# A change to a kernel

A Trainium2 kernel in Tile. Each change is traced through the code before it is run; then its result is given, and at the end why.

## The inputs

From the reference program:

~~~python
D_MODEL = 1024
BATCH = 1
SEQ = 256
DEPTH = 2
D_PLE = 256
D_POOL = 512
D_CONV = D_MODEL - D_POOL
POOL_WINDOWS = (2, 4, 8, 16)
N_POOL_GROUPS = len(POOL_WINDOWS)
POOL_GROUP_DIM = D_POOL // N_POOL_GROUPS
CONV_WIDTH = 31
D_IN_PROJ = D_POOL + 2 * D_CONV
D_FF_DENSE = 2816
N_EXPERTS = 8
TOP_K = 2
D_FF_EXPERT = 3584
N_DENSE = (DEPTH + 1) // 2
N_MOE = DEPTH // 2
DEEPNORM_ALPHA = (2.0 * DEPTH) ** 0.25
DEEPNORM_BETA = (8.0 * DEPTH) ** -0.25
LN_EPS = 1e-5
kernel_name = "hybrid_pool_conformer_moe_deepnorm"
_drawn_inputs = setup_inputs
def setup_inputs(seed: int = 0) -> dict:
    key = jax.random.key(seed)
    ks = iter(jax.random.split(key, 32))
    f32 = jnp.float32
    def nrm(shape, scale):
        return jax.random.normal(next(ks), shape, f32) * scale
    def gain(shape):
        return 1.0 + nrm(shape, 0.02)
    L = DEPTH
    return {
        "x": nrm((BATCH, SEQ, D_MODEL), 1.0),
        "p": nrm((DEPTH, BATCH, SEQ, D_PLE), 1.0),
        "w_in": nrm((L, D_MODEL, D_IN_PROJ), D_MODEL ** -0.5),
        "pool_w": nrm((L, N_POOL_GROUPS, POOL_GROUP_DIM, POOL_GROUP_DIM), POOL_GROUP_DIM ** -0.5),
        "pool_scale": gain((L, D_POOL)),
        "conv_w": nrm((L, CONV_WIDTH, D_CONV), CONV_WIDTH ** -0.5),
        "conv_b": nrm((L, D_CONV), 0.02),
        "conv_ln_g": gain((L, D_CONV)),
        "conv_ln_b": nrm((L, D_CONV), 0.02),
        "conv_pw": nrm((L, D_CONV, D_CONV), D_CONV ** -0.5),
        "w_out": nrm((L, D_MODEL, D_MODEL), DEEPNORM_BETA * D_MODEL ** -0.5),
        "ln1_g": gain((L, D_MODEL)),
        "ln1_b": nrm((L, D_MODEL), 0.02),
        "dense_w1": nrm((N_DENSE, D_MODEL, D_FF_DENSE), D_MODEL ** -0.5),
        "dense_w3": nrm((N_DENSE, D_MODEL, D_FF_DENSE), D_MODEL ** -0.5),
        "dense_w2": nrm((N_DENSE, D_FF_DENSE, D_MODEL), DEEPNORM_BETA * D_FF_DENSE ** -0.5),
        "router_w": nrm((N_MOE, D_MODEL, N_EXPERTS), D_MODEL ** -0.5),
        "exp_w1": nrm((N_MOE, N_EXPERTS, D_MODEL, D_FF_EXPERT), D_MODEL ** -0.5),
        "exp_w3": nrm((N_MOE, N_EXPERTS, D_MODEL, D_FF_EXPERT), D_MODEL ** -0.5),
        "exp_w2": nrm((N_MOE, N_EXPERTS, D_FF_EXPERT, D_MODEL), DEEPNORM_BETA * D_FF_EXPERT ** -0.5),
        "ln2_g": gain((L, D_MODEL)),
        "ln2_b": nrm((L, D_MODEL), 0.02),
        "ple_gate_w": nrm((L, D_MODEL, D_MODEL), D_MODEL ** -0.5),
        "ple_w": nrm((L, D_PLE, D_MODEL), DEEPNORM_BETA * D_PLE ** -0.5),
    }
def setup_inputs(seed=0):
    import zlib
    import numpy as np
    out = dict(_drawn_inputs(seed))
    spreads = {}
    factors = {'pool_scale': 7.327, 'conv_b': 5.899, 'conv_ln_g': 7.109, 'conv_ln_b': 8.0}
    for name, (base, spread) in spreads.items():
        noise = np.random.default_rng([zlib.crc32(name.encode()), seed]).standard_normal(out[name].shape)
        drawn = base * np.exp(spread * noise) if base else spread * noise
        out[name] = __import__('jax').numpy.asarray(drawn.astype(out[name].dtype))
    for name, factor in factors.items():
        out[name] = (out[name] * factor).astype(out[name].dtype)
    return out
~~~

## The kernel

This version passes the check below. Parts that the changes do not touch are left out, as marked.

~~~python
from contextlib import ExitStack
import numpy as np
import concourse.bass as bass
import concourse.tile as tile
from concourse import mybir
from concourse._compat import with_exitstack
F32 = mybir.dt.float32
F32R = mybir.dt.float32r
I32 = mybir.dt.int32
AF = mybir.ActivationFunctionType
ALU = mybir.AluOpType
AX = mybir.AxisListType
PSUM = bass.MemoryType.PSUM
P = 128
D = 1024
S = 256
L = 2
KD = D // P
NPOOL = 512
NCONV = 512
TAPS = 31
NG = 4
POOL_WINDOWS = (2, 4, 8, 16)
DFF = 2816
DFE = 3584
NE = 8
FE = DFE // 512
ALPHA = (2.0 * L) ** 0.25
EPS = 1e-5
DENSE_CHUNKS = [(c * 512, min(512, DFF - c * 512)) for c in range((DFF + 511) // 512)]
ND = len(DENSE_CHUNKS)
SLOTS = 14
HL_PRE, HL_MOE = 10, 5
DIRECT = ("plw", "wo0", "pw", "ple")
DT = 20
V_CW, V_CB, V_PS = 0, 124, 128
NV = 132
C_ID, C_LT, C_ONE, C_IOTA, C_TIE = 0, 128, 256, 384, 512
NC_ = C_TIE + 64
class Weights:
    def __init__(self, nc, pool):
        self.nc, self.pool = nc, pool
        self.items, self.loads, self.names = [], [], {}
        self.loaded = self.made = 0
        self.hl, self.cap = HL_PRE, 0
    def add(self, name, src, k, n):
        direct = name[:-1] in DIRECT
        m = k if direct else 1024 // n
        for j in range(0, k, m):
            self.names.setdefault(name, []).append(len(self.items))
            self.items.append(dict(load=len(self.loads), at=j * n, k=m, n=n, direct=direct, done=False))
        self.loads.append((src, k * n))
    def slot(self, n, dt=F32):
        return self.pool.tile([P, 2048], dt, tag="w", name="w")[:, :n]
    def load(self, upto, pieces=1):
        while self.loaded < min(upto, len(self.loads)):
            src, n = self.loads[self.loaded]
            t = self.slot(n)
            for i in range(pieces):
                s = slice(i * n // pieces, (i + 1) * n // pieces)
                self.nc.sync.dma_start(t[:, s], src[:, s])
            self.loads[self.loaded] = t
            self.loaded += 1
    def live(self, direct):
        return sum(1 for it in self.items[:self.made] if it["direct"] == direct and not it["done"])
    def advance(self, least, rest=None):
        nc = self.nc
        rest = rest or nc.vector
        while self.made < len(self.items):
            it = self.items[self.made]
            if self.made > least and (self.made >= self.cap or not it["direct"] and self.live(False) >= self.hl):
                break
            assert it["direct"] or self.live(False) < self.hl
            self.load(it["load"] + 1)
            k, n, w = it["k"], it["n"], self.loads[it["load"]]
            w = w[:, it["at"]:it["at"] + k * n]
            v = lambda t: t.rearrange("p (k n) -> p k n", k=k)
            if it["direct"]:
                it["F"] = v(w)
            else:
                t = self.slot(2048, F32R)
                h, l = t[:, :k * n], t[:, 1024:1024 + k * n]
                nc.scalar.copy(h, w)
                rest.tensor_tensor(l, w, h.bitcast(F32), op=ALU.subtract)
                it["H"], it["L"] = v(h), v(l)
            self.made += 1
        nxt = self.items[self.made]["load"] if self.made < len(self.items) else len(self.loads)
        self.load(nxt + SLOTS - self.hl - self.live(True))
    def prepare(self, name, parts=None, rest=None):
        ids = self.names[name]
        self.advance(ids[len(ids) - 1 if parts is None else parts - 1], rest)
    def get(self, i):
        self.advance(i)
        return self.items[i]
    def one(self, name):
        return self.names[name][0], self.get(self.names[name][0])["F"]
    def done(self, i):
        self.items[i]["done"] = True
class Split:
    def __init__(self, h, l, f=None):
        self.h, self.l, self.f = h, l, f
    def __getitem__(self, key):
        return Split(*(None if t is None else t[key] for t in (self.h, self.l, self.f)))
@with_exitstack
def trunk(ctx: ExitStack, tc: tile.TileContext, a: dict, out: bass.AP):
    nc = tc.nc
    cp = ctx.enter_context(tc.tile_pool(name="cp", bufs=1))
    wp = ctx.enter_context(tc.tile_pool(name="wp", bufs=SLOTS))
    ap = ctx.enter_context(tc.tile_pool(name="ap", bufs=1))
    sm = ctx.enter_context(tc.tile_pool(name="sm", bufs=2))
    pacc = ctx.enter_context(tc.tile_pool(name="pacc", bufs=4, space=PSUM))
    pmm = ctx.enter_context(tc.tile_pool(name="pmm", bufs=4, space=PSUM))
    def acc(name):
        return pacc.tile([P, 512], F32, tag="acc", name=name)
    def mmt(name):
        return pmm.tile([P, 512], F32, tag="mm", name=name)
    def tl(tag, shape, dt=F32):
        return ap.tile([P] + shape, dt, tag=tag, name=tag)
    W = Weights(nc, wp)
    for l in range(L):
        for b in range(2):
            W.add(f"wg{b}{l}", a["w_gv"][l, 0, b], KD, 256)
            W.add(f"wv{b}{l}", a["w_gv"][l, 1, b], KD, 256)
        for k in range(2):
            W.add(f"wu{l}", a["w_u"][l, :, k * 2048:(k + 1) * 2048], 4, 512)
        W.add(f"plw{l}", a["w_small"][l, :, 2048:2560], 4, P)
        for c in range(2):
            W.add(f"wo0{l}", a["w_out"][l, c, :, 0:2048], 4, 512)
        for c in range(2):
            W.add(f"ple{l}", a["ple_w"][l, c], 2, 512)
        W.add(f"pw{l}", a["w_small"][l, :, 0:2048], 4, 512)
        for c in range(2):
            W.add(f"wo1{l}", a["w_out"][l, c, :, 2048:4096], 4, 512)
        def up_items(tag, w1, w3, nf):
            for t, src in (("w1", w1), ("w3", w3)):
                for b in range(0, KD * nf, 2048):
                    W.add(f"{t}{tag}", src[:, b:b + 2048], 2048 // nf, nf)
        def down_items(tag, w2, nf):
            for b in range(0, nf // P * D, 2048):
                W.add(f"w2{tag}", w2[:, b:b + 2048], 2, D)
        if l % 2 == 0:
            units = [(f"d{c}", a["dense_w1"][c], a["dense_w3"][c], a["dense_w2"][c], nf)
                     for c, (f0, nf) in enumerate(DENSE_CHUNKS)]
        else:
            units = [(f"e{e}_{c}", a["exp_w1"][e, c], a["exp_w3"][e, c], a["exp_w2"][e, c], 512)
                     for e in range(NE) for c in range(FE)]
        for i, (tag, w1, w3, w2, nf) in enumerate(units):
            up_items(tag, w1, w3, nf)
            if i:
                down_items(units[i - 1][0], units[i - 1][3], units[i - 1][4])
        down_items(units[-1][0], units[-1][3], units[-1][4])
        for c in range(2):
            for b in range(2):
                W.add(f"gate{c}{l}", a["ple_gate_w"][l, c, :, b * 2048:(b + 1) * 2048], 4, 512)
    def half(t, h):
        return t[:, :, h * P:(h + 1) * P]
    xF = tl("xF", [2, KD, P])
    nc.sync.dma_start(xF[:, 0], a["xT"][0])
    W.load(1, 2)
    nc.sync.dma_start(xF[:, 1], a["xT"][1])
    W.load(2, 2)
    con = cp.tile([P, NC_], F32, name="con")
    nc.sync.dma_start(con, a["con"])
    vec = cp.tile([P, L, NV], F32, name="vec")
    nc.sync.dma_start(vec, a["vec"])
    W.load(6)
    xr = [tl(f"xr{h}", [D]) for h in range(2)]
    ident = con[:, C_ID:C_ID + P]
    ltri = con[:, C_LT:C_LT + P]
    ones = con[:, C_ONE:C_ONE + P]
    iota = con[:, C_IOTA:C_IOTA + P]
    tie = con[:, C_TIE:C_TIE + 64].rearrange("p (e f) -> p e f", e=NE)
    neghalf = cp.tile([P, 1], F32, name="neghalf")
    nc.vector.memset(neghalf, -0.5)
    dummy = cp.tile([P, 1], F32, name="dummy")
    def table(func):
        nc.scalar.activation(dummy, neghalf, func)
    def split_into(dst, src):
        nc.scalar.copy(dst.h, src)
        nc.vector.tensor_sub(dst.l, src, dst.h.bitcast(F32))
        if dst.f is not None:
            nc.scalar.copy(dst.f, src)
    def new_xT(f=None):
        return [Split(tl(f"xH{h}", [KD, P], F32R), tl(f"xL{h}", [KD, P], F32R), None if f is None else f[:, h])
                for h in range(2)]
    def bank(t, n):
        return t[:, :n * P].rearrange("p (i t) -> p i t", i=n)
    def transposes(src, n):
        t = mmt("tr")
        for i in range(n):
            nc.tensor.transpose(t[:, i * P:(i + 1) * P], src[:, i * P:(i + 1) * P], ident)
        return bank(t, n)
    def to_xT(dst, src, c):
        split_into(dst[:, 4 * c:4 * c + 4, :], transposes(src[:, c * 512:(c + 1) * 512], 4))
    def mm(ps, x, it, cols, start, stop):
        if it["direct"]:
            nc.tensor.matmul(ps, x.f, it["F"][cols], start=start, stop=stop)
        else:
            wh, wl = it["H"][cols], it["L"][cols]
            nc.tensor.matmul(ps, x.h, wh, start=start, stop=False)
            nc.tensor.matmul(ps, x.h, wl, start=False, stop=False)
            nc.tensor.matmul(ps, x.l, wh, start=False, stop=stop)
    ALL = slice(None)
    def proj(ids, ps, x, k0=0, first=True, last=True, free=False):
        at = k0
        for n, i in enumerate(ids):
            it = W.get(i)
            for j in range(it["k"]):
                mm(ps[:, :it["n"]], x[:, at, :], it, (ALL, j), first and n == 0 and j == 0,
                   last and n == len(ids) - 1 and j == it["k"] - 1)
                at += 1
            if free:
                W.done(i)
    def both(name, pss, xs):
        ids = W.names[name]
        at = 0
        for n, i in enumerate(ids):
            for ps, x in zip(pss, xs):
                proj([i], ps, x, at, n == 0, n == len(ids) - 1, x is xs[-1])
            at += W.items[i]["k"]
    def norm_scalars(srcs):
        st = sm.tile([P, 2, 6], F32, tag="st", name="st")
        for i, s_ in enumerate(srcs):
            nc.vector.bn_stats(st[:, i], s_)
        mv = sm.tile([P, 2], F32, tag="mv", name="mv")
        nc.vector.bn_aggr(mv, st[:, :len(srcs)].rearrange("p a b -> p (a b)"))
        ve = sm.tile([P, 1], F32, tag="ve", name="ve")
        nc.vector.tensor_scalar_add(ve, mv[:, 1:2], EPS)
        rs = sm.tile([P, 1], F32, tag="rs", name="rs")
        nc.gpsimd.tensor_tensor(rs, ve, neghalf, op=ALU.pow)
        return mv[:, 0:1], rs
    def gains(l, name, n, tag, q=nc.gpsimd):
        r = []
        for s in "gb":
            t = tl(f"{tag}{s}", [n])
            q.dma_start(t, a[f"{name}_{s}"][l:l + 1, :].to_broadcast([P, n]))
            r.append(t)
        return r
    def norm_begin(x, psums):
        cs = [x[:, c * 512:(c + 1) * 512] for c in range(2)]
        if psums is not None:
            for c in range(2):
                nc.vector.scalar_tensor_tensor(cs[c], cs[c], ALPHA, psums[c], op0=ALU.mult, op1=ALU.add)
        return norm_scalars(cs)
    def norm_apply(gb, x, scalars, c):
        cs = slice(c * 512, (c + 1) * 512)
        mu, rs = scalars
        nc.vector.scalar_tensor_tensor(x[:, cs], x[:, cs], mu, gb[0][:, cs], op0=ALU.subtract, op1=ALU.mult)
        nc.vector.scalar_tensor_tensor(x[:, cs], x[:, cs], rs, gb[1][:, cs], op0=ALU.mult, op1=ALU.add)
    def norm(gb, x, psums):
        sc = norm_begin(x, psums)
        for c in range(2):
            norm_apply(gb, x, sc, c)
    def embedding(l, ple, pT, c, h):
        i = W.names[f"ple{l}"][c]
        w = W.get(i)["F"]
        ps = mmt("ps_ple")
        for k in range(2):
            nc.tensor.matmul(ps, pT[:, k, h * P:(h + 1) * P], w[:, k, :], start=k == 0, stop=k == 1)
        if h:
            W.done(i)
        return lambda: nc.scalar.copy(ple[h][:, c * 512:(c + 1) * 512], ps)
    def mixer(l, xT, xr, late):
# ... lines 264 to 274 left out
        pT = tl("pT", [2, S])
# ... lines 276 to 301 left out
        def taps(b, lo=0, hi=DT):
            n = TAPS - DT
            for t in range(lo, hi):
                for i in range(2):
                    tap(b, i, t)
                for u_ in range(t * n // DT, (t + 1) * n // DT):
                    for i in range(2):
                        tap(b, i, DT + u_)
            if hi == DT:
                for i in range(2):
                    nc.vector.tensor_add(yc[:, 2 * b + i], yc[:, 2 * b + i], part[b][:, i])
        def gate(b, h):
            pg = acc("ps_g")
            proj(W.names[f"wg{b}{l}"], pg, xT[h], free=h == 1)
            nc.scalar.activation(vb[b][h], pg[:, :256], AF.Sigmoid)
        def value(b, h):
            pv = acc("ps_v")
            proj(W.names[f"wv{b}{l}"], pv, xT[h], free=h == 1)
            return lambda: nc.vector.tensor_mul(vb[b][h], pv[:, :256], vb[b][h])
        def turn(b, h):
            nc.scalar.copy(vT[b][:, :, 32 + h * P:32 + (h + 1) * P], transposes(vb[b][h], 2))
# ... lines 323 to 343 left out
        ps = [acc("ps_u") for h in range(2)]
# ... lines 345 to 355 left out
        for g in range(NG):
            m = mw[g // 2][:, g % 2]
            ps = mmt("ps_d")
            nc.tensor.matmul(ps[:, :S], u[0][:, g * P:(g + 1) * P], m[:, 0:S], start=True, stop=False)
            nc.tensor.matmul(ps[:, P:S], u[1][:, g * P:(g + 1) * P], m[:, S:S + P], start=False, stop=True)
            nc.scalar.copy(catP[:, g, :], ps[:, :S])
        taps(1, 4, 8)
        for g in range(NG):
            ps = mmt("ps_y")
            nc.tensor.matmul(ps[:, :S], plw[:, g, :], catP[:, g, :], start=True, stop=True)
            nc.scalar.activation(catP[:, g, :], ps[:, :S], AF.Copy, scale=vec[:, l, V_PS + g:V_PS + g + 1])
        W.done(i)
        taps(1, 8)
        gb = gains(l, "ln1", D, "n")
        W.prepare(f"wo1{l}")
        mix = [[acc("ps_o") for c in range(2)] for h in range(2)]
        for c in range(2):
            i = W.names[f"wo0{l}"][c]
            for h in range(2):
                proj([i], mix[h][c], Split(None, None, half(catP, h)), last=False)
            W.done(i)
        ple = [tl(f"ple{h}", [D]) for h in range(2)]
        ts = []
        for h in range(2):
            t = mmt("ps_t")
            for ct in range(4):
                nc.tensor.transpose(t[:, ct * P:(ct + 1) * P], yc[:, ct, h * P:(h + 1) * P], ident)
            ts.append(t)
        catC = [Split(tl(f"gH{h}", [4, P], F32R), tl(f"gL{h}", [4, P], F32R)) for h in range(2)]
        sT, copies = [], []
        for h in range(2):
            copies.append(embedding(l, ple, pT, 0, h))
            mu, rs = norm_scalars([ts[h]])
            nc.vector.scalar_tensor_tensor(v[h], ts[h], mu, cgb[0], op0=ALU.subtract, op1=ALU.mult)
            nc.vector.scalar_tensor_tensor(v[h], v[h], rs, cgb[1], op0=ALU.mult, op1=ALU.add)
            nc.scalar.activation(v[h], v[h], AF.Silu)
            sT.append(tl(f"g{h}", [4, P]))
            nc.scalar.copy(sT[h], transposes(v[h], 4))
        ipw, pw = W.one(f"pw{l}")
        for f in copies:
            f()
        for h in range(2):
            ps = mmt("ps_pw")
            for m in range(4):
                for k in range(4):
                    nc.tensor.matmul(ps[:, m * P:(m + 1) * P], pw[:, k, m * P:(m + 1) * P], sT[h][:, k],
                                     start=k == 0, stop=k == 3)
            split_into(catC[h], bank(ps, 4))
        W.done(ipw)
        if l % 2 == 0:
            W.prepare("w1d0")
        def project(h):
            for c in range(2):
                proj(W.names[f"wo1{l}"][2 * c:2 * c + 2], mix[h][c], catC[h], first=False, free=h == 1)
        return gb, mix, project, ple, pT
    def silu(p1, nf, h):
        s_ = tl(f"s{h}", [512])
        nc.scalar.activation(s_[:, :nf], p1[:, :nf], AF.Silu)
        return s_
    def glu(s_, p3, nf, h, gate=None):
        g = tl(f"g{h}", [512])
        if gate is None:
            nc.vector.tensor_mul(g[:, :nf], p3[:, :nf], s_[:, :nf])
        else:
            nc.vector.scalar_tensor_tensor(g[:, :nf], p3[:, :nf], gate, s_[:, :nf], op0=ALU.mult, op1=ALU.mult)
        return g
    def hidden(g, nf, h):
        n = nf // P
        gT = Split(tl(f"gH{h}", [4, P], F32R), tl(f"gL{h}", [4, P], F32R))
        split_into(gT[:, :n, :], transposes(g, n))
        return gT
    def down(ids, accs, gT, first, last, free):
        for n, i in enumerate(ids):
            it = W.get(i)
            for c in range(2):
                mm(accs[c], gT[:, n, :], it, (ALL, 0, slice(c * 512, (c + 1) * 512)),
                   first and n == 0, last and n == len(ids) - 1)
            if free:
                W.done(i)
    def dense(l, xr, gb1, mix, project, ple, pT):
        xT = new_xT()
        project(0)
# ... lines 438 to 442 left out
        sc = norm_begin(xr[1], mix[1])
        copies = [embedding(l, ple, pT, 1, h) for h in range(2)]
        gs, prev = [None] * 2, [None] * 2
# ... lines 446 to 462 left out
        gb = gains(l, "ln2", D, "n")
        accs = [[acc("f") for _ in range(2)] for _ in range(2)]
        W.cap = W.names["w2d%d" % (ND - 1)][-1] + 1
# ... lines 466 to 481 left out
        gT = [None] * 2
# ... lines 483 to 491 left out
        xT2 = new_xT()
        for c in range(2):
            to_xT(xT2[0], xr[0], c)
        sc = norm_begin(xr[1], accs[1])
        for c in range(2):
            norm_apply(gb, xr[1], sc, c)
        def late():
            for c in range(2):
                to_xT(xT2[1], xr[1], c)
        return xT2, late
    def select(e, posm, gate, base, par):
        sel = tl(f"m{par}", [2, P])
        cc = tl(f"cc{par}", [2, 2])
        for h in range(2):
            nc.vector.tensor_scalar_add(cc[:, h, 0:1], posm[:, h, bass.ds(e, 1)], -float(base))
            nc.vector.tensor_copy(cc[:, h, 1:2], gate[:, h, bass.ds(e, 1)])
            nc.vector.tensor_scalar(sel[:, h], iota, cc[:, h, 0:1], None, op0=ALU.is_equal)
        ps = mmt("ps_sel")
        for h in range(2):
            nc.tensor.transpose(ps[:, h * P:(h + 1) * P], sel[:, h], ident)
        selT = tl(f"m{2 + par}", [2, P], F32R)
        nc.scalar.copy(selT, bank(ps, 2))
        ps = mmt("ps_gsl")
        for h in range(2):
            nc.tensor.matmul(ps[:, 0:1], sel[:, h], cc[:, h, 1:2], start=h == 0, stop=h == 1)
        gsl = tl(f"gsl{par}", [1])
        nc.vector.tensor_copy(gsl, ps[:, 0:1])
        return sel, selT, gsl
    def gather(sel, xr, par, blocks=(0, 1), xg=None):
        xg = xg or Split(tl(f"xH{par}", [KD, P], F32R), tl(f"xL{par}", [KD, P], F32R))
        for b in blocks:
            t = mmt("ps_xg")
            for i in range(4):
                k = b * 4 + i
                for h in range(2):
                    nc.tensor.matmul(t[:, i * P:(i + 1) * P], xr[h][:, k * P:(k + 1) * P], sel[:, h],
                                     start=h == 0, stop=h == 1)
            split_into(xg[:, b * 4:b * 4 + 4, :], bank(t, 4))
        return xg
    def evacuate(accs):
        y = Split(tl("cat", [2, 512], F32R), tl("yc", [2, 512], F32R))
        for c in range(2):
            split_into(y[:, c, :], accs[c])
        return y
    def scatter(selT, y, yacc):
        for h in range(2):
            for c in range(2):
                ps = mmt("ps_sc")
                nc.tensor.matmul(ps, selT[:, h], y.h[:, c], start=True, stop=False)
                nc.tensor.matmul(ps, selT[:, h], y.l[:, c], start=False, stop=True)
                yo = yacc[h][:, c * 512:(c + 1) * 512]
                nc.vector.tensor_add(yo, yo, ps)
    def extra(e, posm, gate, xr, yacc):
        sel, selT, gsl = select(e, posm, gate, P, 1)
        xg = gather(sel, xr, 1)
        accs = [acc("y") for _ in range(2)]
        def item(name, c, b, k):
            w = tl("yc", [1024])
            nc.sync.dma_start(w, a[name][bass.ds(e, 1), c, :, b * 1024:(b + 1) * 1024].rearrange("o p f -> (o p) f"))
            s = Split(tl("cat", [1024], F32R), tl("cg", [1024], F32R))
            split_into(s, w)
            v = lambda t: t.rearrange("p (k n) -> p k n", k=k)
            return dict(direct=False, H=v(s.h), L=v(s.l))
        for c in range(FE):
            pp = []
            for name in ("exp_w1", "exp_w3"):
                ps = mmt("po")
                for b in range(4):
                    it = item(name, c, b, 2)
                    for j in range(2):
                        k = b * 2 + j
                        mm(ps, xg[:, k, :], it, (ALL, j), k == 0, k == KD - 1)
                pp.append(ps)
            gT = hidden(glu(silu(pp[0], 512, 1), pp[1], 512, 1, gsl), 512, 1)
            for b in range(4):
                it = item("exp_w2", c, b, 1)
                for n in range(2):
                    mm(accs[n], gT[:, b, :], it, (ALL, 0, slice(n * 512, (n + 1) * 512)),
                       c == 0 and b == 0, c == FE - 1 and b == 3)
        scatter(selT, evacuate(accs), yacc)
    def moe(l, xr, gb1, mix, project, ple, pT):
        xT = new_xT()
        project(0)
        norm(gb1, xr[0], mix[0])
        project(1)
        for c in range(2):
            to_xT(xT[0], xr[0], c)
        W.hl = HL_MOE
        norm(gb1, xr[1], mix[1])
        wr = tl("wr", [KD, NE])
        nc.gpsimd.dma_start(wr, a["router"])
        wrs = tl("wrs", [KD, 2, NE], F32R)
        split_into(Split(wrs[:, :, 0], wrs[:, :, 1]), wr)
        lg = tl("lg", [2, NE])
        msk = tl("msk", [2, NE])
        gate = tl("gate", [2, NE])
        posm = tl("posm", [2, NE])
        for h in range(2):
            if h:
                for f in [embedding(l, ple, pT, 1, j) for j in range(2)]:
                    f()
                for c in range(2):
                    to_xT(xT[1], xr[1], c)
            ps = mmt("ps_r")
            for k in range(KD):
                xh, xl = xT[h].h[:, k, :], xT[h].l[:, k, :]
                if k:
                    nc.tensor.matmul(ps[:, :NE], xl, wrs[:, k, 0], start=False, stop=False)
                nc.tensor.matmul(ps[:, :2 * NE], xh, wrs[:, k].rearrange("p a e -> p (a e)"),
                                 start=k == 0, stop=k == KD - 1)
                if not k:
                    nc.tensor.matmul(ps[:, :NE], xl, wrs[:, k, 0], start=False, stop=False)
            nc.vector.tensor_copy(lg[:, h], ps[:, NE:2 * NE])
            nc.vector.tensor_add(lg[:, h], lg[:, h], ps[:, :NE])
            lh = lg[:, h]
            rows = lh[:, :, None].to_broadcast([P, NE, NE])
            cols = lh[:, None, :].to_broadcast([P, NE, NE])
            gt = sm.tile([P, NE, NE], F32, tag="gt", name="gt")
            eq = sm.tile([P, NE, NE], F32, tag="eq", name="eq")
            nc.vector.tensor_tensor(gt, cols, rows, op=ALU.is_gt)
            nc.vector.tensor_tensor(eq, cols, rows, op=ALU.is_equal)
            nc.vector.tensor_mul(eq, eq, tie)
            nc.vector.tensor_add(gt, gt, eq)
            rank = sm.tile([P, NE], F32, tag="rank", name="rank")
            nc.vector.tensor_reduce(rank, gt, axis=AX.X, op=ALU.add)
            nc.vector.tensor_scalar(msk[:, h], rank, 2.0, None, op0=ALU.is_lt)
            mx = sm.tile([P, 8], F32, tag="mx", name="mx")
            nc.vector.max(mx, lh)
            df = sm.tile([P, 2], F32, tag="df", name="df")
            nc.vector.tensor_sub(df[:, 0:1], mx[:, 0:1], mx[:, 1:2])
            nc.vector.tensor_sub(df[:, 1:2], mx[:, 1:2], mx[:, 0:1])
            gp = sm.tile([P, 2], F32, tag="gp", name="gp")
            nc.scalar.activation(gp, df, AF.Sigmoid)
            o1 = sm.tile([P, NE], F32, tag="o1", name="o1")
            nc.vector.tensor_scalar(o1, rank, 0.0, gp[:, 0:1], op0=ALU.is_equal, op1=ALU.mult)
            nc.vector.tensor_scalar(gate[:, h], rank, 1.0, gp[:, 1:2], op0=ALU.is_equal, op1=ALU.mult)
            nc.vector.tensor_add(gate[:, h], gate[:, h], o1)
        ps = mmt("ps_pos")
        nc.tensor.matmul(ps[:, 0:NE], ltri, msk[:, 0], start=True, stop=True)
        nc.tensor.matmul(ps[:, NE:2 * NE], ones, msk[:, 0], start=True, stop=False, skip_group_check=True)
        nc.tensor.matmul(ps[:, NE:2 * NE], ltri, msk[:, 1], start=False, stop=True, skip_group_check=True)
        nc.tensor.matmul(ps[:, 2 * NE:3 * NE], ones, msk[:, 0], start=True, stop=False, skip_group_check=True)
        nc.tensor.matmul(ps[:, 2 * NE:3 * NE], ones, msk[:, 1], start=False, stop=True, skip_group_check=True)
        off = sm.tile([P, 2, NE], F32, tag="off", name="off")
        nc.vector.tensor_scalar(off, msk, -512.0, 512.0, op0=ALU.mult, op1=ALU.add)
        nc.vector.tensor_add(posm.rearrange("p h e -> p (h e)"), off.rearrange("p h e -> p (h e)"), ps[:, 0:2 * NE])
        cmax = sm.tile([P, 1], F32, tag="cmax", name="cmax")
        nc.vector.tensor_reduce(cmax, ps[:, 2 * NE:3 * NE], axis=AX.X, op=ALU.max)
        ci = sm.tile([P, 1], I32, tag="ci", name="ci")
        nc.vector.tensor_copy(ci, cmax)
        yacc2 = tl("xF", [2, D])
        yacc = [yacc2[:, h] for h in range(2)]
        for h in range(2):
            nc.vector.tensor_scalar_mul(yacc[h], xr[h], ALPHA)
        gb = gains(l, "ln2", D, "n")
        W.cap = W.names[f"gate1{l}"][-1] + 1
        more = lambda: over(ci, posm, gate, xr, yacc)
        experts(posm, gate, xr, yacc, more)
        W.hl = HL_PRE
        xT2 = new_xT()
        sc = [norm_begin(yacc[h], None) for h in range(1)]
        for c in range(2):
            norm_apply(gb, yacc[0], sc[0], c)
            to_xT(xT2[0], yacc[0], c)
        norm(gb, yacc[1], None)
        def late():
            for c in range(2):
                to_xT(xT2[1], yacc[1], c)
        return xT2, yacc, late
    def over(ci, posm, gate, xr, yacc):
        cnt = nc.values_load(ci[0:1, 0:1], min_val=0, max_val=S)
        with tc.If(cnt > P):
            with tc.For_i(0, NE, 1) as e:
                extra(e, posm, gate, xr, yacc)
    def experts(posm, gate, xr, yacc, more):
        def begin(e):
            return select(e, posm, gate, 0, e % 2)
        nxt = begin(0)
        nxt = nxt[1:] + (gather(nxt[0], xr, 0),)
        prev = pend = None
        for e in range(NE):
            selT, gsl, xg = nxt
            accs = [acc("y") for _ in range(2)]
            for c in range(FE):
                par = c % 2
                p1 = mmt("p1")
                both(f"w1e{e}_{c}", [p1], [xg])
                s_ = silu(p1, 512, par)
                if e + 1 < NE:
                    if c == 2:
                        sel, selT1, gsl1 = begin(e + 1)
                    if c == 3:
                        xg1 = gather(sel, xr, (e + 1) % 2, (0,))
                    if c == 4:
                        gather(sel, xr, (e + 1) % 2, (1,), xg1)
                        nxt = selT1, gsl1, xg1
                p3 = mmt("p3")
                both(f"w3e{e}_{c}", [p3], [xg])
                g = glu(s_, p3, 512, par, gsl)
                if prev is not None:
                    pe, pc, paccs, pgT, pselT = prev
                    ids = W.names[f"w2e{pe}_{pc}"]
                    down(ids, paccs, pgT, pc == 0, pc == FE - 1, True)
                    if pc == FE - 1:
                        pend = pselT, evacuate(paccs)
                prev = e, c, accs, hidden(g, 512, par), selT
                if e == 0 and c == 0:
                    more()
                if pend is not None and c == 1:
                    scatter(*pend, yacc)
                    pend = None
        pe, pc, paccs, pgT, pselT = prev
        down(W.names[f"w2e{pe}_{pc}"], paccs, pgT, False, True, True)
        scatter(pselT, evacuate(paccs), yacc)
    def embed_gate(l, xT, late, xr, ple, last):
        xTn = None if last else new_xT()
        def combine(h, c, ps):
            cs = slice(c * 512, (c + 1) * 512)
            sg = tl(f"s{h}", [512])
            nc.scalar.activation(sg, ps, AF.Sigmoid)
            nc.vector.tensor_mul(sg, sg, ple[h][:, cs])
            nc.vector.tensor_add(xr[h][:, cs], sg, xr[h][:, cs])
            if last:
                nc.sync.dma_start(out[h * P:(h + 1) * P, cs], xr[h][:, cs])
        for c in range(2):
            ids = W.names[f"gate{c}{l}"]
            for h in range(2):
                ps = acc("ps_gate")
                proj(ids[:2], ps, xT[h], last=False, free=h == 1)
                if c == 0 and h == 0:
                    late()
                    W.prepare(f"gate1{l}")
                if c == 1 and not last:
                    to_xT(xTn[h], xr[h], 0)
                proj(ids[2:], ps, xT[h], 4, first=False, free=h == 1)
                combine(h, c, ps)
            if c == 0 and not last:
                W.prepare(f"wv0{l + 1}")
        if not last:
            to_xT(xTn[0], xr[0], 1)
        return xTn, lambda: to_xT(xTn[1], xr[1], 1)
    table(AF.Sigmoid)
    xT = new_xT()
    for h in range(2):
        split_into(xT[h], xF[:, h])
        W.prepare("wg00" if h == 0 else "wv00")
    late = lambda: None
    for l in range(L):
        xr1 = xr
# ... lines 741 to 745 left out
        xT, late = embed_gate(l, xT, late, xr, r[3], l == L - 1)
# ... lines 747 to 761 left out
def cols(w, n):
    K, N = w.shape
    return np.ascontiguousarray(w.reshape(K // P, P, N // n, n).transpose(2, 1, 0, 3)).reshape(N // n, P, (K // P) * n)
def rows(w, r):
    K, N = w.shape
    return np.ascontiguousarray(w.reshape(K // r, r // P, P, N).transpose(0, 2, 1, 3)).reshape(K // r, P, (r // P) * N)
def part(v):
    v = v.reshape(*v.shape[:-1], v.shape[-1] // P, P)
    return np.moveaxis(v, -1, 0)
# ... lines 771 to 788 left out
        for at, name in ((V_CB, "conv_b"), (V_PS, "pool_scale")):
# ... lines 790 to 808 left out
def kernel(**inputs):
# ... lines 810 to 813 left out
    for name, v in layout(inputs).items():
        v = np.ascontiguousarray(v)
        arrays[f"in_{name}"] = v
        aps[name] = nc.dram_tensor(f"in_{name}", v.shape, mybir.dt.from_np(v.dtype), kind="ExternalInput").ap()
    out = nc.dram_tensor("out_0", (S, D), F32, kind="ExternalOutput").ap()
# ... lines 819 to 823 left out
~~~

## The check

Each version is built for the chip and then run in the instruction-level simulator with its race detector on. The run must end, and the outputs must be finite and agree with the reference within bounds. A version can fail by a data race, a semaphore race, a deadlock, NaN or inf, wrong values, a read of memory that it has not written, or a refusal by the build. The simulator fills memory that was never written with NaN and refuses most reads of bytes that still belong to an earlier tile. Tile gives a tile its slot at its first write; tiles of one tag take their slots in the order in which the code first writes them, while other ready work may be reordered; a deadlock over slots is found when the kernel is built.

## Change 1, to the kernel above

~~~diff
--- before.py
+++ after.py
@@ -33,6 +33,7 @@
 HL_PRE, HL_MOE = 10, 5
 DIRECT = ("plw", "wo0", "pw", "ple")
 DT = 20
+MOE_POOL = (("w3", 3),)
 V_CW, V_CB, V_PS = 0, 124, 128
 NV = 132
 C_ID, C_LT, C_ONE, C_IOTA, C_TIE = 0, 128, 256, 384, 512
@@ -43,6 +44,7 @@
         self.items, self.loads, self.names = [], [], {}
         self.loaded = self.made = 0
         self.hl, self.cap = HL_PRE, 0
+        self.slow = set()
     def add(self, name, src, k, n):
         direct = name[:-1] in DIRECT
         m = k if direct else 1024 // n
@@ -65,7 +67,6 @@
         return sum(1 for it in self.items[:self.made] if it["direct"] == direct and not it["done"])
     def advance(self, least, rest=None):
         nc = self.nc
-        rest = rest or nc.vector
         while self.made < len(self.items):
             it = self.items[self.made]
             if self.made > least and (self.made >= self.cap or not it["direct"] and self.live(False) >= self.hl):
@@ -81,7 +82,8 @@
                 t = self.slot(2048, F32R)
                 h, l = t[:, :k * n], t[:, 1024:1024 + k * n]
                 nc.scalar.copy(h, w)
-                rest.tensor_tensor(l, w, h.bitcast(F32), op=ALU.subtract)
+                engine = rest or (nc.gpsimd if self.made in self.slow else nc.vector)
+                engine.tensor_tensor(l, w, h.bitcast(F32), op=ALU.subtract)
                 it["H"], it["L"] = v(h), v(l)
             self.made += 1
         nxt = self.items[self.made]["load"] if self.made < len(self.items) else len(self.loads)
@@ -170,6 +172,8 @@
     ones = con[:, C_ONE:C_ONE + P]
     iota = con[:, C_IOTA:C_IOTA + P]
     tie = con[:, C_TIE:C_TIE + 64].rearrange("p (e f) -> p e f", e=NE)
+    wr = cp.tile([P, KD, NE], F32, name="wr")
+    nc.gpsimd.dma_start(wr, a["router"])
     neghalf = cp.tile([P, 1], F32, name="neghalf")
     nc.vector.memset(neghalf, -0.5)
     dummy = cp.tile([P, 1], F32, name="dummy")
@@ -391,6 +395,8 @@
             nc.scalar.activation(v[h], v[h], AF.Silu)
             sT.append(tl(f"g{h}", [4, P]))
             nc.scalar.copy(sT[h], transposes(v[h], 4))
+        if l % 2:
+            W.prepare("w1e0_0")
         ipw, pw = W.one(f"pw{l}")
         for f in copies:
             f()
@@ -536,7 +542,7 @@
     def scatter(selT, y, yacc):
         for h in range(2):
             for c in range(2):
-                ps = mmt("ps_sc")
+                ps = (acc if c else mmt)("ps_sc")
                 nc.tensor.matmul(ps, selT[:, h], y.h[:, c], start=True, stop=False)
                 nc.tensor.matmul(ps, selT[:, h], y.l[:, c], start=False, stop=True)
                 yo = yacc[h][:, c * 512:(c + 1) * 512]
@@ -571,27 +577,24 @@
         scatter(selT, evacuate(accs), yacc)
     def moe(l, xr, gb1, mix, project, ple, pT):
         xT = new_xT()
+        wrs = tl("wrs", [KD, 2, NE], F32R)
+        split_into(Split(wrs[:, :, 0], wrs[:, :, 1]), wr)
         project(0)
         norm(gb1, xr[0], mix[0])
         project(1)
+        copies = [embedding(l, ple, pT, 1, 0)]
         for c in range(2):
             to_xT(xT[0], xr[0], c)
-        W.hl = HL_MOE
         norm(gb1, xr[1], mix[1])
-        wr = tl("wr", [KD, NE])
-        nc.gpsimd.dma_start(wr, a["router"])
-        wrs = tl("wrs", [KD, 2, NE], F32R)
-        split_into(Split(wrs[:, :, 0], wrs[:, :, 1]), wr)
+        W.prepare("w3e0_0", None, nc.gpsimd)
+        table(AF.Sigmoid)
+        p1, p3 = ([acc(n) for _ in range(2)] for n in ("p1", "p3"))
+        proj(W.names["w1e0_0"], p1[0], xT[0])
+        copies.append(embedding(l, ple, pT, 1, 1))
+        for c in range(2):
+            to_xT(xT[1], xr[1], c)
         lg = tl("lg", [2, NE])
-        msk = tl("msk", [2, NE])
-        gate = tl("gate", [2, NE])
-        posm = tl("posm", [2, NE])
-        for h in range(2):
-            if h:
-                for f in [embedding(l, ple, pT, 1, j) for j in range(2)]:
-                    f()
-                for c in range(2):
-                    to_xT(xT[1], xr[1], c)
+        for h in range(2):
             ps = mmt("ps_r")
             for k in range(KD):
                 xh, xl = xT[h].h[:, k, :], xT[h].l[:, k, :]
@@ -603,29 +606,77 @@
                     nc.tensor.matmul(ps[:, :NE], xl, wrs[:, k, 0], start=False, stop=False)
             nc.vector.tensor_copy(lg[:, h], ps[:, NE:2 * NE])
             nc.vector.tensor_add(lg[:, h], lg[:, h], ps[:, :NE])
-            lh = lg[:, h]
-            rows = lh[:, :, None].to_broadcast([P, NE, NE])
-            cols = lh[:, None, :].to_broadcast([P, NE, NE])
-            gt = sm.tile([P, NE, NE], F32, tag="gt", name="gt")
-            eq = sm.tile([P, NE, NE], F32, tag="eq", name="eq")
-            nc.vector.tensor_tensor(gt, cols, rows, op=ALU.is_gt)
-            nc.vector.tensor_tensor(eq, cols, rows, op=ALU.is_equal)
-            nc.vector.tensor_mul(eq, eq, tie)
-            nc.vector.tensor_add(gt, gt, eq)
-            rank = sm.tile([P, NE], F32, tag="rank", name="rank")
-            nc.vector.tensor_reduce(rank, gt, axis=AX.X, op=ALU.add)
-            nc.vector.tensor_scalar(msk[:, h], rank, 2.0, None, op0=ALU.is_lt)
-            mx = sm.tile([P, 8], F32, tag="mx", name="mx")
-            nc.vector.max(mx, lh)
-            df = sm.tile([P, 2], F32, tag="df", name="df")
-            nc.vector.tensor_sub(df[:, 0:1], mx[:, 0:1], mx[:, 1:2])
-            nc.vector.tensor_sub(df[:, 1:2], mx[:, 1:2], mx[:, 0:1])
-            gp = sm.tile([P, 2], F32, tag="gp", name="gp")
-            nc.scalar.activation(gp, df, AF.Sigmoid)
-            o1 = sm.tile([P, NE], F32, tag="o1", name="o1")
-            nc.vector.tensor_scalar(o1, rank, 0.0, gp[:, 0:1], op0=ALU.is_equal, op1=ALU.mult)
-            nc.vector.tensor_scalar(gate[:, h], rank, 1.0, gp[:, 1:2], op0=ALU.is_equal, op1=ALU.mult)
-            nc.vector.tensor_add(gate[:, h], gate[:, h], o1)
+        proj(W.names["w1e0_0"], p1[1], xT[1], free=True)
+        gate, posm, more = route(lg, xr)
+        W.cap = W.names[f"gate1{l}"][-1] + 1
+        proj(W.names["w3e0_0"], p3[0], xT[0])
+        ss = [silu(p1[h], 512, h) for h in range(2)]
+        for f in copies:
+            f()
+        sel, selT, gsl = select(0, posm, gate, 0, 0)
+        xg = gather(sel, xr, 0)
+        gs = [glu(ss[0], p3[0], 512, 0, gate[:, 0, 0:1])]
+        proj(W.names["w3e0_0"], p3[1], xT[1], free=True)
+        gs.append(glu(ss[1], p3[1], 512, 1, gate[:, 1, 0:1]))
+        W.hl = HL_MOE
+        W.slow = {W.names[f"{w}e{e}_{c}"][j] for e in range(NE) for c in range(FE) for w, j in MOE_POOL}
+        yacc2 = tl("xF", [2, D])
+        yacc = [yacc2[:, h] for h in range(2)]
+        for h in range(2):
+            nc.gpsimd.tensor_scalar_mul(yacc[h], xr[h], ALPHA)
+        gb = gains(l, "ln2", D, "n")
+        def first():
+            t = mmt("tr")
+            for i in range(4):
+                for h in range(2):
+                    nc.tensor.matmul(t[:, i * P:(i + 1) * P], gs[h][:, i * P:(i + 1) * P], sel[:, h],
+                                     start=h == 0, stop=h == 1)
+            gT = Split(tl("gH0", [4, P], F32R), tl("gL0", [4, P], F32R))
+            split_into(gT, bank(t, 4))
+            return gT
+        experts(posm, gate, xr, yacc, (selT, gsl, xg), first, lambda: more(yacc))
+        W.hl = HL_PRE
+        xT2 = new_xT()
+        sc = [norm_begin(yacc[h], None) for h in range(1)]
+        for c in range(2):
+            norm_apply(gb, yacc[0], sc[0], c)
+            to_xT(xT2[0], yacc[0], c)
+        norm(gb, yacc[1], None)
+        def late():
+            for c in range(2):
+                to_xT(xT2[1], yacc[1], c)
+        return xT2, yacc, late
+    def route(lg, xr):
+        msk = tl("msk", [2, NE])
+        gate = tl("gate", [2, NE])
+        posm = tl("posm", [2, NE])
+        gt = tl("gt", [2, NE, NE])
+        eq = tl("eq", [2, NE, NE])
+        rank = tl("rank", [2, NE])
+        mx = tl("mx", [2, 8])
+        df = tl("df", [2, 2])
+        gp = tl("gp", [2, 2])
+        o1 = tl("o1", [2, NE])
+        for h in range(2):
+            nc.vector.max(mx[:, h], lg[:, h])
+        nc.vector.tensor_sub(df[:, :, 0], mx[:, :, 0], mx[:, :, 1])
+        nc.vector.tensor_sub(df[:, :, 1], mx[:, :, 1], mx[:, :, 0])
+        nc.scalar.activation(gp, df, AF.Sigmoid)
+        table(AF.Silu)
+        shape = [P, 2, NE, NE]
+        rows = lg[:, :, :, None].to_broadcast(shape)
+        cols = lg[:, :, None, :].to_broadcast(shape)
+        nc.vector.tensor_tensor(gt, cols, rows, op=ALU.is_gt)
+        nc.vector.tensor_tensor(eq, cols, rows, op=ALU.is_equal)
+        for h in range(2):
+            nc.vector.tensor_mul(eq[:, h], eq[:, h], tie)
+        nc.vector.tensor_add(gt, gt, eq)
+        nc.vector.tensor_reduce(rank, gt, axis=AX.X, op=ALU.add)
+        nc.vector.tensor_scalar(msk, rank, 2.0, None, op0=ALU.is_lt)
+        for h in range(2):
+            nc.vector.tensor_scalar(o1[:, h], rank[:, h], 0.0, gp[:, h, 0:1], op0=ALU.is_equal, op1=ALU.mult)
+            nc.vector.tensor_scalar(gate[:, h], rank[:, h], 1.0, gp[:, h, 1:2], op0=ALU.is_equal, op1=ALU.mult)
+        nc.vector.tensor_add(gate, gate, o1)
         ps = mmt("ps_pos")
         nc.tensor.matmul(ps[:, 0:NE], ltri, msk[:, 0], start=True, stop=True)
         nc.tensor.matmul(ps[:, NE:2 * NE], ones, msk[:, 0], start=True, stop=False, skip_group_check=True)
@@ -639,52 +690,33 @@
         nc.vector.tensor_reduce(cmax, ps[:, 2 * NE:3 * NE], axis=AX.X, op=ALU.max)
         ci = sm.tile([P, 1], I32, tag="ci", name="ci")
         nc.vector.tensor_copy(ci, cmax)
-        yacc2 = tl("xF", [2, D])
-        yacc = [yacc2[:, h] for h in range(2)]
-        for h in range(2):
-            nc.vector.tensor_scalar_mul(yacc[h], xr[h], ALPHA)
-        gb = gains(l, "ln2", D, "n")
-        W.cap = W.names[f"gate1{l}"][-1] + 1
-        more = lambda: over(ci, posm, gate, xr, yacc)
-        experts(posm, gate, xr, yacc, more)
-        W.hl = HL_PRE
-        xT2 = new_xT()
-        sc = [norm_begin(yacc[h], None) for h in range(1)]
-        for c in range(2):
-            norm_apply(gb, yacc[0], sc[0], c)
-            to_xT(xT2[0], yacc[0], c)
-        norm(gb, yacc[1], None)
-        def late():
-            for c in range(2):
-                to_xT(xT2[1], yacc[1], c)
-        return xT2, yacc, late
+        return gate, posm, lambda yacc: over(ci, posm, gate, xr, yacc)
     def over(ci, posm, gate, xr, yacc):
         cnt = nc.values_load(ci[0:1, 0:1], min_val=0, max_val=S)
         with tc.If(cnt > P):
             with tc.For_i(0, NE, 1) as e:
                 extra(e, posm, gate, xr, yacc)
-    def experts(posm, gate, xr, yacc, more):
-        def begin(e):
-            return select(e, posm, gate, 0, e % 2)
-        nxt = begin(0)
-        nxt = nxt[1:] + (gather(nxt[0], xr, 0),)
+    def experts(posm, gate, xr, yacc, nxt, first, more):
         prev = pend = None
         for e in range(NE):
             selT, gsl, xg = nxt
             accs = [acc("y") for _ in range(2)]
             for c in range(FE):
                 par = c % 2
+                if e == 0 and c == 0:
+                    continue
                 p1 = mmt("p1")
                 both(f"w1e{e}_{c}", [p1], [xg])
+                if e == 0 and c == 1:
+                    prev = 0, 0, accs, first(), selT
                 s_ = silu(p1, 512, par)
                 if e + 1 < NE:
-                    if c == 2:
-                        sel, selT1, gsl1 = begin(e + 1)
                     if c == 3:
+                        sel, *nxt = select(e + 1, posm, gate, 0, (e + 1) % 2)
+                    if c == 4:
                         xg1 = gather(sel, xr, (e + 1) % 2, (0,))
-                    if c == 4:
-                        gather(sel, xr, (e + 1) % 2, (1,), xg1)
-                        nxt = selT1, gsl1, xg1
+                    if c == 5:
+                        nxt.append(gather(sel, xr, (e + 1) % 2, (1,), xg1))
                 p3 = mmt("p3")
                 both(f"w3e{e}_{c}", [p3], [xg])
                 g = glu(s_, p3, 512, par, gsl)
@@ -695,7 +727,7 @@
                     if pc == FE - 1:
                         pend = pselT, evacuate(paccs)
                 prev = e, c, accs, hidden(g, 512, par), selT
-                if e == 0 and c == 0:
+                if e == 0 and c == 2:
                     more()
                 if pend is not None and c == 1:
                     scatter(*pend, yacc)
~~~

### Trace

1. The hunks, in diff order.
   - `MOE_POOL` and `self.slow` select some low-half subtractions for GpSimd. In `advance`, the engine is now chosen per item.
   - `wr` moves from `ap` to `cp` and is loaded early.
   - The mixer gains `W.prepare("w1e0_0")` for odd l, before `pw`.
   - `scatter` takes tag `acc` for c=1.
   - `moe` splits `wrs` first. It projects expert 0 chunk 0 ungathered into four `acc` tiles, and sets `cap` and `hl` later. `yacc` scaling moves to GpSimd.
   - `route` batches both halves, with tags in `ap` instead of `sm`.
   - `experts` skips (0,0), calls `first()` at c=1, and runs `more()` at c=2. Select and gather move to c=3, 4, 5.

2. `wr`: who writes it before its first read? `nc.gpsimd.dma_start(wr, a["router"])` fills [P, 8, 8], the same shape as the old tile. `moe` no longer assigns `wr`, so the closure reads the `cp` tile. `split_into` writes `wrs[:, :, 0]` and `wrs[:, :, 1]`, and the router matmuls read both later. The router bytes are in place.

3. Slots at the mixer's new prepare (14 in tag `w`, hl=10). `wo1` has 2 loads of k=4, n=512, hence 4 items, and `w1e0_0` also has 4. Both `wo0` items and `ple[0]` are done, so `ple[1]` and `pw` are the live direct items. Live splits reach 8, below 10, so the assertion holds. The trailing window is 14-10-2 = 2 loads, and 8+2+2 = 12 fits.

4. `W.prepare("w3e0_0", None, nc.gpsimd)` comes after `project(1)` has freed the four `wo1` items. Live splits are 4+4 = 8, with 1 direct and a window of 3, giving 12. The operands are all SBUF, so GpSimd can reach them. The F32R output has the format the vector form wrote. `rest` already selected this engine argument.

5. Does the late `W.hl = HL_MOE` overcommit the slots?
   - After `W.cap` rises, `proj(w3e0_0, p3[0])` sees 4 live and makes 6 more: `w1e0_1` (4) and `w3e0_1` (2). That is 10 splits and a window of 4, exactly 14.
   - In the `p3[1]` projection, each get after a done makes one more. Three are made and four are freed, leaving 9 live: four `w1e0_1`, four `w3e0_1`, one `w2e0_0`.
   - With hl=5 the next `advance` asks for loads up to `nxt + 9`. 9+9 = 18 exceeds 14, so four DMAs must wait for slots.

6. Can those waiting loads form a cycle? The matmuls of `w1e0_1` need only items already split, plus `xg`, whose producers precede them and use no sync DMA. Their four completions free four slots, giving 5+9 = 14. No new split is wanted until live falls below 5. The first `w3e0_1` item done gives 4+9 = 13, and the next split takes slot 14. Consumption is w1, w3, then `w2e0_0`, which is the order of `items`, so `live(False) < hl` holds at each forced make. The overcommit drains without a cycle.

7. `W.slow`: `w3e{e}_{c}` has two loads of k=4, each giving two items, so index 3 exists. `self.made in self.slow` is tested before the increment. The indices agree.

8. The `acc` tag, 4 banks. `mix` holds four, all last read by the two norms. First writes then follow as `p1[0]`, `p1[1]`, `p3[0]`, `p3[1]`. `silu` and `glu` release them before `first()` feeds `down` with `accs`. In a middle expert, c=0 evacuates the old pair, c=1 writes the new pair, then `scatter` needs one `acc` at a time: 3 or 4 of 4. In `extra`, expert 0's pair and extra's pair make 4. `evacuate` precedes `scatter`, so two come free.

9. The `mm` tag, 4 banks. `copies` holds two from the second embedding until after the first `silu` pair. `tr`, `ps_r` and `ps_pos` use the other two, and their readers do not depend on the held copies. `f()` runs before `select`. At e=0, c=1, `p1` is held while `first()` takes one bank, and its scalar copy is queued before `silu(p1)`. No wait points backwards.

10. Overwrites of single-buffered tiles.
    - `gather(sel, xr, 0)` writes `xH0`/`xL0`. All readers of `xT[0]` (router, `p1[0]`, `p3[0]`) come before it. `xT[1]` stays until the `p3[1]` projection, and the next `xH1` writer is later.
    - `gs` uses g0 and g1, read by `first()` before the c=1 `glu` writes g1.
    - `sel` is m0. The next m0 writer is select(2).
    - At c=3, select(e+1) writes the selT tag of e-1, whose scatter ran at c=1.
    - All these reads are issued before the rewrite.

11. `more()` at c=2: `extra` uses par 1 tags (m1, m3, xH1, s1, g1, gH1) plus yc, cat and cg. `down` has consumed c=1's `gH1`, and `prev` holds gH0. Select(1) has not run yet. Expert 0's sums stay open in their own banks, so another bank's `start` cannot clear their bits; the Trainium skill's PSUM page limits that clear to one bank.

12. `route`: `gt[h,e,f]` compares lg[f] with lg[e], and the reduction over f gives the same rank as before. The operands have three free dims (2, 8, 8), within the three-pattern form that the Trainium skill's DVE operand page names, the partition being separate. `mx`, `df`, `gp` and `o1` are fully written before being read. The [h,e,f] tie product is done per h. The old gt/eq pairs in `sm` become equal bytes in `ap`, so space hardly grows. Whether left-out mixer lines reuse these tags cannot be seen.

13. Value of chunk 0: `glu` scales each token by `gate[:, h, 0:1]`. `first()` then sums `gs[h].T @ sel[:, h]` over h, giving [feature, slot]. `sel` is one-hot per slot, so this equals gather, project, activate, scale. Tokens with rank 128 and up match no slot and go to `extra`, which covers all seven chunks. Unselected tokens have gate 0 and no column.

14. `sel, *nxt = select(...)` leaves a list [selT, gsl], and c=5 appends xg. FE=7 reaches c=5, so unpacking three works. For e=7 nothing is replaced or needed. `yacc` is scaled on GpSimd from SBUF, before any scatter.

15. Forecast: no fault survives. The riskiest new access is the weight ring after `W.hl = HL_MOE`, with 18 wanted slots against 14. It is closed by `W.done(i)` on the already split `w1e0_1` items before `advance` makes another. The remaining risk lies in that slot scheduling and in the omitted mixer lines. The version is expected to pass.

Verdict before the run: it passes the check (chance of passing: 82 in 100).

### Result

The version deadlocked.

~~~text
DeadlockException: Deadlock detected!
Tile y_3920 (needed by I-3865, BassTileConditionalBlock from kernel.py::696) is waiting for a slot of tag 'acc' of pool 'pacc' (bufs=4); only 2 of that tag's slots are held (by y_3575, y_3576), but this control-flow block can't start until as many are free as its body uses.
If the tiles on a line above must be live at the same time, raise bufs= for their tag or give some of them another tag.
  line 851, in kernel: with tile.TileContext(nc) as tc, tc.manual_schedule():
~~~

## Trying a fix

The message names tag 'acc' with bufs=4. Tile y_3920, the first sum of `extra`, waits because a control-flow block starts only when as many slots are free as its body uses; y_3575 and y_3576 hold two. Those are expert 0's `accs`: `down` first writes them at c=1, and they stay open past `more()`, now at c=2. Two slots are free. The body writes two `accs`, and its `scatter` now adds two "ps_sc" tiles through `(acc if c else mmt)`. Reuse after `evacuate` evidently does not bring its need down to two. That `scatter` line sets the fault off, together with the later `more()`. The body must need at most two `acc` slots. Moving `more()` before the first `down` would run into the held `s1` of c=1, so `extra` should scatter through `mmt` alone; the static scatters keep `acc`.

~~~diff
--- before.py
+++ after.py
@@ -540,8 +540,8 @@
             split_into(y[:, c, :], accs[c])
         return y
-    def scatter(selT, y, yacc):
+    def scatter(selT, y, yacc, odd=acc):
         for h in range(2):
             for c in range(2):
-                ps = (acc if c else mmt)("ps_sc")
+                ps = (odd if c else mmt)("ps_sc")
                 nc.tensor.matmul(ps, selT[:, h], y.h[:, c], start=True, stop=False)
                 nc.tensor.matmul(ps, selT[:, h], y.l[:, c], start=False, stop=True)
@@ -575,5 +575,5 @@
                     mm(accs[n], gT[:, b, :], it, (ALL, 0, slice(n * 512, (n + 1) * 512)),
                        c == 0 and b == 0, c == FE - 1 and b == 3)
-        scatter(selT, evacuate(accs), yacc)
+        scatter(selT, evacuate(accs), yacc, mmt)
     def moe(l, xr, gb1, mix, project, ple, pT):
         xT = new_xT()
~~~

The block then writes two `acc` tiles in all, and exactly two of four slots are free, so it can start. Its `mm` use returns to that of the passing kernel, and `p1`, `p3` and the transposes of c=2 are released by then. The single-buffered par 1 tags are free as well. The margin is zero, and the overcommitted weight ring or a later scatter could still show a fault that the build had not reached, but both counts close. Chance of passing: 85 in 100.

The patched version passed the check.

The run confirms that the deadlock is gone, without a run on a chip. It does not show how the builder counts reused tiles. The patch cures the fault and gives up the `acc` bank only in `extra`'s scatter. One reason is false: "would run into the held `s1` of c=1". Just before the first `down`, `glu` has already read `s1`; `g1`, still unread by `hidden`, would be in the way.

## Why change 1 failed

The deciding rule is the builder's own, "can't start until as many are free as its body uses": code inside `tc.If(cnt > P)` is placed as one unit, so a release inside it comes too late to help it start. The old kernel was protected twice. Its body wrote only two `acc` tiles, and `more()` at c=0 came before the first `down`, so expert 0's pair held no slot yet.

On a chip. The build stops while the instructions are being ordered, so no program exists and nothing reaches a chip.

The trace in hindsight. Step 8 went wrong: "In `extra`, expert 0's pair and extra's pair make 4. `evacuate` precedes `scatter`, so two come free." It counted slots as in straight-line code and let a release inside the `If` lower what the block needs at its entry. Reuse inside the body is not itself the error: the `mm` tag is reused there in the patched version too. The block must find its slots before it starts.

Step 11 examined the moved `more()` for tags and accumulation bits, and even noted that expert 0's sums stay open, but did not carry that pair into the block's slot demand. Step 15 ranked the weight ring as the riskiest place; the patched version left that ring as it was and passed.

To carry over. When a change adds tiles of a tag inside the body of a control-flow block such as `tc.If`, or moves the block past the first write of long-lived tiles of that tag, compare the slots that the whole body uses with those free at the block's entry. Within a tag of several slots, do not count on releases inside the body to lower that number. The need cannot exceed the tag's `bufs`: the body writes more than four `mm` tiles and still passed with four slots, and a tag with `bufs=1` needs only its one slot.
